# A change to a kernel

A Trainium2 kernel in Tile. Each change is traced through the code before it is run; then its result is given, and at the end why.

## The inputs

From the reference program:

~~~python
D_MODEL = 1024
BATCH = 1
SEQ = 2048
DEPTH = 2
N_A_LAYERS = DEPTH // 2
N_B_LAYERS = DEPTH - N_A_LAYERS
GLA_HEADS = 4
GLA_KEY_DIM = D_MODEL // 2
GLA_VAL_DIM = D_MODEL
GLA_HEAD_K = GLA_KEY_DIM // GLA_HEADS
GLA_HEAD_V = GLA_VAL_DIM // GLA_HEADS
GLA_GATE_RANK = 16
GLA_GATE_NORMALIZER = 16.0
GLA_CHUNK = 64
GLA_SPLITS = [GLA_KEY_DIM, 2 * GLA_KEY_DIM, 2 * GLA_KEY_DIM + GLA_VAL_DIM, 2 * GLA_KEY_DIM + 2 * GLA_VAL_DIM]
GLA_IN_DIM = 2 * GLA_KEY_DIM + 2 * GLA_VAL_DIM + GLA_GATE_RANK
SB_HEADS = 16
SB_HEAD_DIM = D_MODEL // SB_HEADS
SB_WIDTH = SB_HEADS * SB_HEAD_DIM
SB_QBLOCK = 128
RMS_EPS = 1e-6
kernel_name = 'yoco_gla_stickbreaking_adaln'
_first_inputs = setup_inputs
_narrow_inputs = setup_inputs
~~~

The reference program's inputs, by name, type and shape:

~~~text
x: float32 [1, 2048, 1024]
c: float32 [1, 1024]
norm_gain: float32 [2, 1024]
w_ada: float32 [2, 1024, 3072]
b_ada: float32 [2, 3072]
gla_w_in: float32 [1, 1024, 3088]
gla_w_gk2: float32 [1, 16, 512]
gla_b_gk: float32 [1, 512]
gla_o_gain: float32 [1, 256]
gla_w_out: float32 [1, 1024, 1024]
kv_gain: float32 [1024]
kv_w_ada: float32 [1024, 2048]
kv_b_ada: float32 [2048]
w_kv: float32 [1024, 2048]
sb_w_in: float32 [1, 1024, 2048]
sb_w_out: float32 [1, 1024, 1024]
final_gain: float32 [1024]
~~~

## The kernel

This version passes the check below.

~~~python
from contextlib import ExitStack, nullcontext
import numpy as np
import concourse.bass as bass
import concourse.tile as tile
from concourse import mybir
from concourse._compat import with_exitstack
F32 = mybir.dt.float32
F32R = mybir.dt.float32r
AF = mybir.ActivationFunctionType
ALU = mybir.AluOpType
PSUM = bass.MemoryType.PSUM
DRAM = bass.MemoryType.DRAM
P = 128
D = 1024
KT = D // P
SEQ = 2048
TG = 512
NG = SEQ // TG
GH = 4
GV = 256
SBP = 8
EPS = 1e-6
GAINS = (("norm_gain", 16), ("kv_gain", 8), ("final_gain", 8), ("o_gain", 2))
VECS = GAINS + (("c", 8), ("b_ada", 48), ("kv_b_ada", 16), ("b_gk", 4))
GN = 16.0
QS = 128.0 ** -0.5
SCALE_B = 64.0 ** -0.5
@with_exitstack
def yoco_kernel(ctx: ExitStack, tc: tile.TileContext, I: dict, O: dict):
    nc = tc.nc
    cpool = ctx.enter_context(tc.tile_pool(name="cpool", bufs=1))
    act = ctx.enter_context(tc.tile_pool(name="act", bufs=12))
    wraw = ctx.enter_context(tc.tile_pool(name="wraw", bufs=3))
    wsp = ctx.enter_context(tc.tile_pool(name="wsp", bufs=10))
    m4 = ctx.enter_context(tc.tile_pool(name="m4", bufs=14))
    m2 = ctx.enter_context(tc.tile_pool(name="m2", bufs=22))
    pl = ctx.enter_context(tc.tile_pool(name="pl", bufs=4, space=PSUM))
    pz = ctx.enter_context(tc.tile_pool(name="pz", bufs=2, space=PSUM))
    pw = ctx.enter_context(tc.tile_pool(name="pw", bufs=2, space=PSUM))
    po = pl
    dram = ctx.enter_context(tc.tile_pool(name="dram", bufs=1, space=DRAM))
    def t2(name, dt=F32):
        return m2.tile([P, TG], dt, tag="m2", name=name)
    def t4(name, shape, dt=F32):
        return m4.tile(shape, dt, tag="m4", name=name)
    def tact(name):
        return act.tile([P, 2, TG], F32R, tag="act", name=name)
    def bank(pool, name):
        return pool.tile([P, 512], F32, tag=pool.name, name=name)
    PE, ACT, DVE = mybir.EngineType.PE, mybir.EngineType.Activation, mybir.EngineType.DVE
    ctx.enter_context(tc.manual_schedule(engines={PE}))
    ident = cpool.tile([P, P], F32, tag="ident", name="ident")
    nc.gpsimd.memset(ident, 1.0)
    nc.gpsimd.affine_select(ident, ident, pattern=[[-1, P]], compare_op=ALU.is_equal,
                            fill=0.0, base=0, channel_multiplier=1)
    mean_d = cpool.tile([P, P], F32, tag="mean_d", name="mean_d")
    nc.vector.memset(mean_d, 1.0 / D)
    mean_v = cpool.tile([P, P], F32, tag="mean_v", name="mean_v")
    nc.vector.memset(mean_v, 1.0 / GV)
    ones = cpool.tile([P, 1], F32, tag="ones", name="ones")
    nc.vector.memset(ones, 1.0)
    epsc = cpool.tile([P, 1], F32, tag="epsc", name="epsc")
    nc.vector.memset(epsc, EPS)
    vecs = cpool.tile([P, sum(n for _, n in VECS)], F32, tag="vecs", name="vecs")
    nc.sync.dma_start(vecs, I["vecs"])
    off, V = 0, {}
    for name, n in VECS:
        V[name] = vecs[:, off:off + n]
        off += n
    gains = vecs[:, 0:sum(n for _, n in GAINS)]
    nc.vector.tensor_scalar(gains, gains, -0.5, None, op0=ALU.mult)
    c_col, b_ada, norm_gain = V["c"], V["b_ada"], V["norm_gain"]
    kv_b_ada, kv_gain, final_gain = V["kv_b_ada"], V["kv_gain"], V["final_gain"]
    b_gk, o_gain = V["b_gk"], V["o_gain"]
    s_col = cpool.tile([P, KT], F32, tag="s_col", name="s_col")
    nc.scalar.activation(s_col, c_col, AF.Sigmoid)
    nc.vector.tensor_tensor(s_col, s_col, c_col, op=ALU.mult)
    mods = {}
    def load_half(name, src, hf):
        raw = wraw.tile([P, 4, 256], F32, tag="wraw", name=f"wr_{name}_{hf}")
        nc.sync.dma_start(raw, src[:, 4 * hf:4 * hf + 4, :])
        hi = wsp.tile([P, 4, 256], F32R, tag="wsp", name=f"wh_{name}_{hf}")
        lo = wsp.tile([P, 4, 256], F32R, tag="wsp", name=f"wl_{name}_{hf}")
        return raw, hi, lo
    def load_split(name, src):
        out = []
        for hf in range(2):
            raw, hi, lo = load_half(name, src, hf)
            nc.scalar.activation(hi, raw, AF.Copy)
            nc.vector.tensor_tensor(lo, raw, hi.bitcast(F32), op=ALU.subtract)
            out += [(hi[:, j], lo[:, j]) for j in range(4)]
        return out
    def load_scaled(name, src, out, a):
        for hf in range(2):
            raw, hi, lo = load_half(name, src, hf)
            out += [(hi[:, j], lo[:, j]) for j in range(4)]
            for j in range(4):
                kt = 4 * hf + j
                s = a[:, kt:kt + 1]
                with relaxed(100):
                    nc.scalar.activation(hi[:, j], raw[:, j], AF.Copy, scale=s)
                    nc.vector.scalar_tensor_tensor(lo[:, j], raw[:, j], s, hi[:, j].bitcast(F32),
                                                 op0=ALU.mult, op1=ALU.subtract)
                yield
    def mm3(out, w, blk, x, order=range(KT), first=True, last=True):
        end = len(order) - 1
        for i, kt in enumerate(order):
            hi, lo = w[kt]
            hi = hi[:, blk * P:(blk + 1) * P]
            lo = lo[:, blk * P:(blk + 1) * P]
            nc.tensor.matmul(out, hi, x[kt][0], start=first and i == 0, stop=False)
            nc.tensor.matmul(out, hi, x[kt][1], start=False, stop=False)
            nc.tensor.matmul(out, lo, x[kt][0], start=False, stop=last and i == end)
            yield
    def urgent():
        return tc.high_priority(offset=1000)
    def relaxed(n):
        return tc.high_priority(offset=-n) if n else nullcontext()
    def result(gen):
        while True:
            try:
                next(gen)
            except StopIteration as e:
                return e.value
    def run(gen):
        for _ in gen:
            pass
    def chain(*gens):
        for x in gens:
            yield from x
    def pause(n):
        for _ in range(n):
            yield
    def weave(main, *sides):
        for i, _ in enumerate(main):
            for gen, start, every in sides:
                if i >= start and (i - start) % every == 0:
                    next(gen, None)
    class Sumsq:
        def __init__(self, name, n=TG, later=0):
            self.name, self.n, self.acc = name, n, t2(f"ss_{name}")[:, 0:n]
            self.count, self.later = 0, later
        def add(self, x):
            i, self.count = self.count, self.count + 1
            with relaxed(self.later):
                if i == 0:
                    nc.scalar.activation(self.acc, x, AF.Square)
                else:
                    s = t2(f"sq_{self.name}_{i}")[:, 0:self.n]
                    nc.scalar.activation(s, x, AF.Square)
                    nc.vector.tensor_tensor(self.acc, self.acc, s, op=ALU.add)
    def sumsq_steps(name, xs, later=0):
        ss = Sumsq(name, later=later)
        for x in xs:
            ss.add(x)
            yield
        return ss.acc
    def rstd(name, sq, mean, n=TG):
        ms = bank(po, f"ms_{name}")[:, 0:n]
        sq = sq if isinstance(sq, list) else [sq]
        for i, x in enumerate(sq):
            nc.tensor.matmul(ms, mean, x, start=i == 0, stop=i == len(sq) - 1)
        r = t2(f"r_{name}")[:, 0:n]
        q = t2(f"rq_{name}")[:, 0:n]
        nc.scalar.activation(r, ms, AF.Ln, bias=epsc)
        nc.scalar.activation(r, r, AF.Exp, scale=-0.5)
        nc.scalar.activation(q, r, AF.Square)
        nc.vector.scalar_tensor_tensor(q, ms, epsc, q, op0=ALU.add, op1=ALU.mult)
        nc.vector.scalar_tensor_tensor(r, q, -3.0, r, op0=ALU.add, op1=ALU.mult)
        return r
    def split(hi, lo, src):
        nc.scalar.activation(hi, src, AF.Copy)
        nc.vector.tensor_tensor(lo, src, hi.bitcast(F32), op=ALU.subtract)
        return hi, lo
    def ada_rows(name, w, j, pool):
        acc = t4(f"aa_{name}_{j}", [P, D])
        for kt in range(KT):
            raw = pool.tile([P, D], F32, tag=pool.name, name=f"wa_{name}_{j}_{kt}")
            nc.sync.dma_start(raw, w[kt * P:(kt + 1) * P, j * D:(j + 1) * D])
            s = s_col[:, kt:kt + 1]
            if kt == 0:
                nc.vector.tensor_scalar(acc, raw, s, None, op0=ALU.mult)
            else:
                nc.vector.scalar_tensor_tensor(acc, raw, s, acc, op0=ALU.mult, op1=ALU.add)
            yield
        return acc
    def ada_sum(pc, acc):
        for f in range(8):
            nc.tensor.matmul(pc[:, f:f + 1], acc[:, f * P:(f + 1) * P], ones, start=True, stop=True)
    def new_cond(name, n):
        mods[name] = cpool.tile([P, 8 * n], F32, tag=f"cond_{name}", name=f"cond_{name}")
        return mods[name]
    def ada(name, w, b, j0, n):
        cond = new_cond(name, n)
        for j in range(n):
            acc = yield from ada_rows(name, w, j0 + j, wraw)
            for _ in range(3):
                yield
            pc = bank(po, f"pc_{name}_{j}")
            ada_sum(pc, acc)
            nc.vector.tensor_tensor(cond[:, 8 * j:8 * j + 8], pc[:, 0:8],
                                    b[:, 8 * (j0 + j):8 * (j0 + j) + 8], op=ALU.add)
            yield
    def modulation(name, gain, cond):
        a = cpool.tile([P, KT], F32, tag=f"a_{name}", name=f"a_{name}")
        nc.vector.scalar_tensor_tensor(a, cond[:, 8:16], 1.0, gain, op0=ALU.add, op1=ALU.mult)
        return a, cond[:, 0:8]
    x1_d = [dram.tile([P, KT, TG], F32, tag=f"x1_{g}", name=f"x1_{g}") for g in range(NG)]
    xn_d = [dram.tile([P, KT, 2, TG], F32, tag=f"xn_{g}", name=f"xn_{g}") for g in range(NG)]
    og_d = [dram.tile([P, SBP, TG], F32, tag=f"og_{g}", name=f"og_{g}") for g in range(NG)]
    def load_x(g, i, name="x"):
        t = t4(f"{name}_{g}_{i}", [P, 2, TG])
        nc.sync.dma_start(t, I["x"][g][:, 2 * i:2 * i + 2, :])
        return [t[:, 0], t[:, 1]]
    def normed_in(T):
        r = rstd(f"x{T.g}", T.ss, mean_d)
        yield
        yield
        for i in range(4):
            xs = load_x(T.g, i, "xx")
            for j in range(2):
                modulate(T, 2 * i + j, xs[j], r)
                yield
    def new_h(g, kt):
        name = f"h_{g}_{kt}"
        return tact(name) if kt < 4 else t4(name, [P, 2, TG], F32R)
    def modulate(T, kt, src, r):
        a, b = mods["l0m"]
        h = new_h(T.g, kt)
        xn = t2(f"xn_{T.g}_{kt}")
        nc.vector.tensor_tensor(xn, src, r, op=ALU.mult)
        nc.scalar.activation(xn, xn, AF.Identity, bias=b[:, kt:kt + 1], scale=a[:, kt:kt + 1])
        T.hs.append(split(h[:, 0], h[:, 1], xn))
    def start():
        T = start_group(0)
        w = I["w_ada"][0]
        rows = [ada_rows("l0", w, j, act) for j in range(2)]
        xs, sq = [], []
        for i in range(4):
            xs += load_x(0, i)
            for kt in (2 * i, 2 * i + 1):
                sq.append(t2(f"sq_x0_{kt}"))
                nc.scalar.activation(sq[kt], xs[kt], AF.Square)
        for _ in range(6):
            next(rows[0])
        r = rstd("x0", sq, mean_d)
        cond, pcs = new_cond("l0", 2), []
        for j in range(2):
            acc = result(rows[j])
            if j:
                gate_weights()
                ahead.append(next(blocks))
            pcs.append(bank(po, f"pc_l0_{j}"))
            ada_sum(pcs[j], acc)
        for j in range(2):
            cols = slice(8 * j, 8 * j + 8)
            nc.vector.tensor_tensor(cond[:, cols], pcs[j][:, 0:8], b_ada[:, cols], op=ALU.add)
        a, b = mods["l0m"] = modulation("l0", norm_gain[:, 0:8], cond)
        def scaled(kt):
            h = new_h(0, kt)
            xn = t2(f"xn_0_{kt}")
            nc.vector.scalar_tensor_tensor(xn, xs[kt], a[:, kt:kt + 1], r, op0=ALU.mult, op1=ALU.mult)
            nc.scalar.activation(h[:, 0], xn, AF.Identity, bias=b[:, kt:kt + 1])
            return h, xn
        ready = [scaled(0)]
        for kt in range(KT):
            if kt + 1 < KT:
                ready.append(scaled(kt + 1))
            h, xn = ready[kt]
            nc.vector.scalar_tensor_tensor(h[:, 1], xn, b[:, kt:kt + 1], h[:, 0].bitcast(F32),
                                           op0=ALU.add, op1=ALU.subtract)
            T.hs.append((h[:, 0], h[:, 1]))
        return T
    masks = cpool.tile([P, 2, TG], mybir.dt.bfloat16, tag="masks", name="masks")
    nc.gpsimd.memset(masks, 1.0)
    nc.gpsimd.memset(masks[:, 0].rearrange("p (c t) -> p c t", t=64)[:, :, 0:1], 0.0)
    nc.gpsimd.memset(masks[:, 1].rearrange("p (c t) -> p c t", t=128)[:, :, 0:1], 0.0)
    states = [t4(f"state{i}", [P, GH, GV]) for i in range(2)]
    nc.gpsimd.memset(states[0], 0.0)
    lrw = cpool.tile([P, KT, 32], F32R, tag="lrw", name="lrw")
    gk2 = cpool.tile([96, 512], F32R, tag="gk2", name="gk2")
    def gate_weights():
        raw = m2.tile([P, KT, 16], F32, tag="m2", name="lrw_raw")
        nc.sync.dma_start(raw, I["w_lr"])
        raw2 = m2.tile([96, 512], F32, tag="m2", name="gk2_raw")
        nc.sync.dma_start(raw2, I["w_gk2"])
        with urgent():
            nc.scalar.activation(lrw[:, :, 0:16], raw, AF.Copy)
            nc.vector.tensor_tensor(lrw[:, :, 16:32], raw, lrw[:, :, 0:16].bitcast(F32), op=ALU.subtract)
            nc.scalar.activation(gk2, raw2, AF.Copy)
            nc.vector.tensor_tensor(gk2[64:96], raw2[64:96], gk2[64:96].bitcast(F32), op=ALU.subtract)
    def gate_low_rank(T):
        pr = bank(po, f"plr_{T.g}")
        for kt in range(KT):
            nc.tensor.matmul(pr[0:32], lrw[:, kt], T.hs[kt][0], start=kt == 0, stop=False)
            nc.tensor.matmul(pr[0:32], lrw[:, kt], T.hs[kt][1], start=False, stop=kt == KT - 1)
            yield
        T.lr = t2(f"lr_{T.g}", F32R)
        with urgent():
            hi, lo, again = T.lr[0:32], T.lr[32:64], T.lr[64:96]
            nc.scalar.activation(hi, pr[0:32], AF.Copy)
            nc.scalar.activation(again, pr[0:32], AF.Copy)
            nc.vector.tensor_tensor(lo, pr[0:32], hi.bitcast(F32), op=ALU.subtract)
    def gate(T, h):
        n = f"{T.g}_{h}"
        u = bank(po, f"u_{n}")
        nc.tensor.matmul(u, gk2[:, h * P:(h + 1) * P], T.lr[0:96], start=True, stop=True)
        bg = b_gk[:, h:h + 1]
        gk = t2(f"gk_{n}")
        e = t2(f"e_{n}")
        nc.vector.tensor_scalar(gk, u, bg, 0.0, op0=ALU.add, op1=ALU.min)
        nc.scalar.activation(e, u, AF.Abs, bias=bg)
        nc.scalar.activation(e, e, AF.Exp, scale=-1.0)
        nc.scalar.activation(e, e, AF.Ln, bias=1.0)
        nc.vector.tensor_tensor(gk, gk, e, op=ALU.subtract)
        b64 = e
        b128 = t2(f"b128_{n}")
        b64c = b64.rearrange("p (c t) -> p c t", t=64)
        b128c = b128.rearrange("p (c t) -> p c t", t=128)
        nc.vector.tensor_tensor_scan(b64, masks[:, 0], gk, 0.0, ALU.mult, ALU.add)
        nc.vector.tensor_tensor_scan(b128, masks[:, 1], gk, 0.0, ALU.mult, ALU.add)
        bl = m2.tile([P, 8], F32, tag="bl", name=f"bl_{n}", bufs=2)
        nc.vector.tensor_scalar(bl[:, 0:4], b128c[:, :, 127], 1.0 / GN, None, op0=ALU.mult)
        nc.vector.tensor_scalar(bl[:, 4:8], b64c[:, 0::2, 63], 1.0 / GN, None, op0=ALU.mult)
        G = Piece()
        G.ke, G.kf, G.kn, G.qe, G.qf = gk, t2(f"kf_{n}"), t2(f"kn_{n}"), b64, b128
        nc.scalar.activation(G.ke, b64, AF.Exp, scale=-1.0 / GN)
        for s in range(4):
            nc.scalar.activation(G.kf[:, s * P:(s + 1) * P], b128[:, s * P:(s + 1) * P], AF.Exp,
                                 bias=bl[:, s:s + 1], scale=-1.0 / GN)
            nc.scalar.activation(G.kn[:, s * 64:(s + 1) * 64], b64c[:, 2 * s, :], AF.Exp,
                                 bias=bl[:, 4 + s:5 + s], scale=-1.0 / GN)
        nc.scalar.activation(G.qe, b64, AF.Exp, scale=1.0 / GN)
        nc.scalar.activation(G.qf, b128, AF.Exp, scale=1.0 / GN)
        G.dec = m2.tile([P, 4], F32, tag="dec", name=f"dec_{n}", bufs=3)
        nc.scalar.activation(G.dec, bl[:, 0:4], AF.Exp)
        T.G[h] = G
    def qkv(T, h):
        n = f"{T.g}_{h}"
        wv = next_weight()
        v = t4(f"v_{n}", [P, 4, GV])
        for half in range(2):
            pv = bank(pl, f"pv_{n}_{half}")
            steps = [(kt, s) for s in range(2) for kt in range(KT)]
            if T.g == h == half == 0:
                steps.sort()
            for i, (kt, s) in enumerate(steps):
                o = pv[:, s * GV:(s + 1) * GV]
                hi, lo = wv[kt]
                t0 = (2 * half + s) * P
                xh, xl = T.hs[kt][0][:, t0:t0 + P], T.hs[kt][1][:, t0:t0 + P]
                nc.tensor.matmul(o, xh, hi, start=i == 0, stop=False)
                nc.tensor.matmul(o, xh, lo, start=False, stop=False)
                nc.tensor.matmul(o, xl, hi, start=False, stop=i == len(steps) - 1)
                if i % 2:
                    yield
            with urgent():
                nc.scalar.activation(v[:, 2 * half:2 * half + 2], pv, AF.Copy)
        wkq = next_weight()
        G = T.G[h]
        G.v = v
        pk = bank(pl, f"pk_{n}")
        yield from mm3(pk, wkq, 0, T.hs)
        with urgent():
            nc.vector.tensor_tensor(G.ke, pk, G.ke, op=ALU.mult)
            kn = G.kn[:, 0:256].rearrange("p (c t) -> p c t", t=64)
            nc.vector.tensor_tensor(kn, pk.rearrange("p (c t) -> p c t", t=64)[:, 0::2, :], kn, op=ALU.mult)
            nc.vector.tensor_tensor(G.kf, pk, G.kf, op=ALU.mult)
        pq = bank(pl, f"pq_{n}")
        yield from mm3(pq, wkq, 1, T.hs)
        with urgent():
            nc.vector.scalar_tensor_tensor(G.qe, pq, QS, G.qe, op0=ALU.mult, op1=ALU.mult)
            nc.vector.scalar_tensor_tensor(G.qf, pq, QS, G.qf, op0=ALU.mult, op1=ALU.mult)
    def gla(T, h):
        n = f"{T.g}_{h}"
        G = T.G.pop(h)
        psc = bank(pw, f"psc_{n}")
        for s in range(4):
            c0 = s * P
            nc.tensor.matmul(psc[:, c0:c0 + P], G.ke[:, c0:c0 + P], G.qe[:, c0:c0 + P], start=True, stop=True)
            nc.tensor.matmul(psc[0:64, c0 + 64:c0 + P], G.kn[:, s * 64:(s + 1) * 64],
                             G.qe[:, c0 + 64:c0 + P], start=True, stop=True)
            yield
        sc = t2(f"sc_{n}")
        with urgent():
            nc.scalar.activation(sc, psc, AF.Copy)
        sc3 = sc.rearrange("p (c t) -> p c t", t=P)
        nc.gpsimd.affine_select(sc3, sc3, pattern=[[0, 4], [1, P]], compare_op=ALU.is_ge,
                                fill=0.0, base=0, channel_multiplier=-1)
        pkt = bank(pw, f"pkt_{n}")
        for s in range(4):
            nc.tensor.transpose(pkt[:, s * P:(s + 1) * P], G.kf[:, s * P:(s + 1) * P], ident)
        kft = t2(f"kft_{n}")
        with urgent():
            nc.vector.tensor_copy(kft, pkt)
        for _ in range(6):
            yield
        pos = [bank(pz, f"po_{n}_{v2}") for v2 in range(2)]
        old, new = states[T.g % 2][:, h], states[(T.g + 1) % 2][:, h]
        part = t4(f"st_{n}", [P, 3, GV])
        st = [old] + [part[:, i] for i in range(3)] + [new]
        for s in range(4):
            cols = slice(s * P, (s + 1) * P)
            for v2 in range(2):
                nc.tensor.matmul(pos[v2][:, cols], G.v[:, s, v2 * P:(v2 + 1) * P], sc[:, cols],
                                 start=s == 0, stop=False)
            if s % 2 == 0:
                pst = bank(pw, f"pst_{n}_{s}")
            inc = [pst[:, i * GV:(i + 1) * GV] for i in range(2)]
            nc.tensor.matmul(inc[s % 2], kft[:, cols], G.v[:, s], start=True, stop=True)
            if s % 2:
                with urgent():
                    for i in range(2):
                        j = s - 1 + i
                        nc.vector.scalar_tensor_tensor(st[j + 1], st[j], G.dec[:, j:j + 1], inc[i],
                                                       op0=ALU.mult, op1=ALU.add)
            yield
        for _ in range(8):
            yield
        for s in range(4):
            cols = slice(s * P, (s + 1) * P)
            for v2 in range(2):
                nc.tensor.matmul(pos[v2][:, cols], st[s][:, v2 * P:(v2 + 1) * P], G.qf[:, cols],
                                 start=False, stop=s == 3)
            yield
        with urgent():
            ss = result(sumsq_steps(f"o{n}", pos))
        for _ in range(5):
            yield
        r = rstd(f"o{n}", ss, mean_v)
        on = t4(f"on_{n}", [P, 2, TG])
        for v2 in range(2):
            nc.vector.scalar_tensor_tensor(on[:, v2], pos[v2], o_gain[:, v2:v2 + 1], r,
                                           op0=ALU.mult, op1=ALU.mult)
        T.on[h] = on
        yield
    def out_gate(T, h):
        n = f"{T.g}_{h}"
        wg = next_weight()
        for v2 in range(2):
            pg = bank(pl, f"pg_{n}_{v2}")
            yield from mm3(pg, wg, v2, T.hs)
            sg = t2(f"sg_{n}_{v2}")
            nc.scalar.activation(sg, pg, AF.Sigmoid)
            nc.vector.tensor_tensor(sg, pg, sg, op=ALU.mult)
            T.sg[h, v2] = sg
    def gated(T, h):
        on = T.on.pop(h)
        for v2 in range(2):
            sg = T.sg.pop((h, v2))
            nc.vector.tensor_tensor(sg, on[:, v2], sg, op=ALU.mult)
            og = tact(f"og_{T.g}_{h}_{v2}")
            T.og.append(split(og[:, 0], og[:, 1], sg))
    def out_proj(T):
        g = T.g
        gt = mods["g0"]
        T.x1 = []
        for fp in range(4):
            w = next_weight()
            x1 = t4(f"x1_{g}_{fp}", [P, 2, TG])
            nc.sync.dma_start(x1, I["x"][g][:, 2 * fp:2 * fp + 2, :])
            py = [bank(pl, f"py_{g}_{2 * fp + j}") for j in range(2)]
            for hf in range(2) if fp == 0 else ():
                for j in range(2):
                    yield from mm3(py[j], w, j, T.og, range(4 * hf, 4 * hf + 4), hf == 0, hf == 1)
            for j in range(2):
                f = 2 * fp + j
                if fp:
                    yield from mm3(py[j], w, j, T.og)
                with relaxed(100):
                    nc.vector.scalar_tensor_tensor(x1[:, j], py[j], gt[:, f:f + 1], x1[:, j],
                                                 op0=ALU.mult, op1=ALU.add)
                T.x1.append(x1[:, j])
            nc.sync.dma_start(x1_d[g][:, 2 * fp:2 * fp + 2, :], x1)
    def normed_out(T):
        g = T.g
        ss = yield from sumsq_steps(f"y{g}", T.x1, 100)
        for _ in range(10):
            yield
        r = rstd(f"y{g}", ss, mean_d)
        for f in range(KT):
            nc.vector.tensor_tensor(T.x1[f], T.x1[f], r, op=ALU.mult)
            xn = tact(f"x1n_{g}_{f}")
            split(xn[:, 0], xn[:, 1], T.x1[f])
            nc.sync.dma_start(xn_d[g][:, f], xn.bitcast(F32))
            yield
    class Piece:
        pass
    def start_group(g):
        T = Piece()
        T.g, T.hs, T.G, T.on, T.sg, T.og = g, [], {}, {}, {}, []
        return T
    def squares_in(T):
        T.ss = yield from sumsq_steps(f"x{T.g}", (x for i in range(4) for x in load_x(T.g, i)))
    def call(f, *a):
        f(*a)
        yield
    def weight_blocks():
        for g in range(NG):
            seq = [("v", 0), ("kq", 0), ("v", 1), ("kq", 1), ("v", 2), ("kq", 2), ("g", 0),
                   ("v", 3), ("kq", 3), ("g", 1), ("g", 2), ("g", 3)] + [("out0", i) for i in range(4)]
            for kind, i in seq:
                yield load_split(f"{kind}{g}_{i}", I["w_" + kind][i])
    blocks = weight_blocks()
    ahead = []
    def next_weight():
        if not ahead:
            ahead.append(next(blocks))
        w = ahead.pop()
        n = next(blocks, None)
        if n is not None:
            ahead.append(n)
        return w
    sides = []
    def spawn(gen, delay=0, every=1):
        sides.append([gen, delay, every])
        return gen
    def play(main):
        for _ in main:
            for f in list(sides):
                if f[1] > 0:
                    f[1] -= 1
                else:
                    f[1] = f[2] - 1
                    try:
                        next(f[0])
                    except StopIteration:
                        sides.remove(f)
    def heads(T):
        for h in range(GH):
            while T.ready <= h:
                yield
            yield from gla(T, h)
    def gates(T):
        for h in range(GH):
            while h not in T.on or (h, 1) not in T.sg:
                yield
            gated(T, h)
            yield
    def is_ready(T):
        T.ready += 1
        yield
    biases = cpool.tile([P, 4 * SBP], F32, tag="biases", name="biases")
    def bias_sums(i):
        which, m = (("w_kv", "kvm"), ("w_qg", "l1m"))[i]
        b = mods[m][1]
        def total(p, acc):
            pb = bank(po, f"pb_{i}_{p}")[:, 0:2 * P]
            for j in range(2):
                nc.tensor.transpose(pb[:, j * P:(j + 1) * P], acc[:, j * P:(j + 1) * P], ident)
            at = 4 * p + 2 * i
            nc.vector.tensor_reduce(biases[:, at:at + 2], pb.rearrange("p (j t) -> p j t", j=2),
                                    axis=mybir.AxisListType.X, op=ALU.add)
        def load(p, hf):
            raw = wsp.tile([P, 4, 256], F32R, tag="wsp", name=f"wb_{i}_{p}_{hf}").bitcast(F32)
            nc.sync.dma_start(raw, I[which][p][:, 4 * hf:4 * hf + 4, :])
            return raw
        seq = [(p, hf) for p in range(SBP) for hf in range(2)]
        raw, before = load(*seq[0]), None
        for n, (p, hf) in enumerate(seq):
            yield
            if hf == 0:
                acc = t2(f"bs_{i}_{p}")[:, 0:2 * P]
            with relaxed(200):
                for j in range(4):
                    kt = 4 * hf + j
                    s = b[:, kt:kt + 1]
                    if kt == 0:
                        nc.vector.tensor_scalar(acc, raw[:, j], s, None, op0=ALU.mult)
                    else:
                        nc.vector.scalar_tensor_tensor(acc, raw[:, j], s, acc, op0=ALU.mult, op1=ALU.add)
            if hf == 0 and before:
                total(*before)
            before = p, acc
            if n + 1 < len(seq):
                raw = load(*seq[n + 1])
        yield
        total(*before)
    def layer0():
        with tc.manual_schedule(engines={PE, ACT, DVE, mybir.EngineType.SP}):
            T = start()
        after = iter(())
        slow = ada("g0", I["w_ada"][0], b_ada, 2, 1)
        for g in range(NG):
            T.ready = 0
            first = qkv(T, 0)
            for _ in gate_low_rank(T):
                if g == 0:
                    next(first)
            spawn(slow, 1, 9)
            spawn(call(gate, T, 0), 3)
            spawn(after, 10, 2)
            extra = spawn(bias_sums(g - 2), 10, 12) if g > 1 else iter(())
            mix, gat = spawn(heads(T)), spawn(gates(T))
            N = start_group(g + 1) if g + 1 < NG else None
            for h, g_h in ((0, ()), (1, ()), (2, (0,)), (3, (1, 2, 3))):
                if h + 1 < GH:
                    spawn(call(gate, T, h + 1), 14)
                yield from first if h == 0 else qkv(T, h)
                spawn(is_ready(T), 6)
                for i in g_h:
                    if i == 2 and N:
                        spawn(squares_in(N), 8, 1)
                    yield from out_gate(T, i)
            run(mix)
            run(gat)
            into = normed_in(N) if N else prepare_pair(0)
            spawn(into, 2, 4 if N else 3)
            yield from out_proj(T)
            run(into)
            run(slow)
            run(extra)
            after = normed_out(T)
            if g == 0:
                slow = ada("kv", I["kv_w_ada"], kv_b_ada, 0, 2)
            if g == 1:
                mods["kvm"] = modulation("kv", kv_gain, mods["kv"])
                slow = ada("l1", I["w_ada"][1], b_ada[:, 24:48], 0, 3)
            if g == 2:
                mods["l1m"] = modulation("l1", norm_gain[:, 8:16], mods["l1"])
                mods["g1"] = mods["l1"][:, 16:24]
            T = N
        last.append(after)
    A, B = slice(0, 64), slice(64, 128)
    def new_weights(p):
        W = Piece()
        W.w = {}
        return W
    def pair_weights(p, W, i):
        which, m = (("w_kv", "kvm"), ("w_qg", "l1m"))[i]
        W.w[which] = []
        return load_scaled(f"{which}{p}", I[which][p], W.w[which], mods[m][0])
    def pair_bias(p, i):
        at = 4 * p + 2 * i
        return biases[:, at:at + 1], biases[:, at + 1:at + 2]
    LIN_STEPS = 4 * KT + 1
    def pair_linear(p, g, W, Ls):
        L = Piece()
        prev = Ls[g - 1] if g else None
        Ls.append(L)
        xs = []
        for kt in range(KT):
            x = tact(f"xb_{p}_{g}_{kt}")
            nc.sync.dma_start(x.bitcast(F32), xn_d[g][:, kt])
            xs.append((x[:, 0], x[:, 1]))
        n = f"{p}_{g}"
        pv = bank(pl, f"lv_{n}")
        yield from mm3(pv, W.w["w_kv"], 1, xs)
        bk, bv = pair_bias(p, 0)
        vt = t2(f"vt_{n}")
        nc.scalar.activation(vt, pv, AF.Identity, bias=bv)
        L.last = m2.tile([P, 1], F32, tag="vlast", name=f"vl_{n}", bufs=2)
        nc.gpsimd.tensor_copy(L.last, vt[:, TG - 1:TG])
        dv = t2(f"dv_{n}")
        nc.vector.tensor_tensor(dv[:, 1:], vt[:, 0:TG - 1], vt[:, 1:], op=ALU.subtract)
        if prev is None:
            nc.gpsimd.tensor_scalar(dv[:, 0:1], vt[:, 0:1], -1.0, None, op0=ALU.mult)
        else:
            nc.gpsimd.tensor_tensor(dv[:, 0:1], prev.last, vt[:, 0:1], op=ALU.subtract)
        pk = bank(pl, f"lk_{n}")
        yield from mm3(pk, W.w["w_kv"], 0, xs)
        L.k = t4(f"k_{n}", [P, 2, TG], F32R)
        nc.scalar.activation(L.k[A, 0], pk[A], AF.Identity, bias=bk[A])
        nc.scalar.activation(L.k[B, 1], pk[B], AF.Identity, bias=bk[B])
        nc.vector.scalar_tensor_tensor(L.k[B, 0], pk[A], bk[A], L.k[A, 0].bitcast(F32),
                                       op0=ALU.add, op1=ALU.subtract)
        nc.vector.scalar_tensor_tensor(L.k[A, 1], pk[B], bk[B], L.k[B, 1].bitcast(F32),
                                       op0=ALU.add, op1=ALU.subtract)
        pq = bank(pl, f"lq_{n}")
        yield from mm3(pq, W.w["w_qg"], 0, xs)
        bq, bgt = pair_bias(p, 1)
        L.q = t4(f"q_{n}", [P, 2, TG], F32R)
        L.ql = [t2(f"ql{h}_{n}", F32R) for h in range(2)]
        nc.scalar.activation(L.q[A, 0], pq[A], AF.Identity, bias=bq[A])
        nc.scalar.activation(L.q[B, 1], pq[B], AF.Identity, bias=bq[B])
        nc.vector.scalar_tensor_tensor(L.ql[0][A], pq[A], bq[A], L.q[A, 0].bitcast(F32),
                                       op0=ALU.add, op1=ALU.subtract)
        nc.vector.scalar_tensor_tensor(L.ql[1][B], pq[B], bq[B], L.q[B, 1].bitcast(F32),
                                       op0=ALU.add, op1=ALU.subtract)
        for x in (L.q[:, 0], L.q[:, 1]), L.ql:
            nc.sync.dma_start(x[0][B].bitcast(F32), x[0][A].bitcast(F32))
            nc.sync.dma_start(x[1][A].bitcast(F32), x[1][B].bitcast(F32))
        pg = bank(pl, f"lg_{n}")
        for i, _ in enumerate(mm3(pg, W.w["w_qg"], 1, xs)):
            yield
            if i == 5:
                pd = bank(pl, f"pd_{n}")
                for s in range(4):
                    nc.tensor.transpose(pd[:, s * P:(s + 1) * P], dv[:, s * P:(s + 1) * P], ident)
                L.v = t4(f"v2_{n}", [P, 4, 2, 2, 64], F32R)
                pd4 = pd.rearrange("p (s h d) -> p s h d", s=4, h=2)
                nc.scalar.activation(L.v[:, :, :, 0], pd4, AF.Copy)
                nc.vector.tensor_tensor(L.v[:, :, :, 1], pd4, L.v[:, :, :, 0].bitcast(F32), op=ALU.subtract)
        L.g = t2(f"g_{n}")
        nc.scalar.activation(L.g, pg, AF.Sigmoid, bias=bgt)
        nc.vector.scalar_tensor_tensor(L.g, pg, bgt, L.g, op0=ALU.add, op1=ALU.mult)
    class Unit:
        def __init__(self, p, g, h, c, Ls, before):
            self.p, self.g, self.h, self.c = p, g, h, c
            self.Ls, self.before = Ls, before
            self.diag = c == g
            self.n = f"{p}_{g}_{h}_{c}"
            self.S, self.split = [], []
        def scores(self, tb):
            L, h, diag = self.Ls[self.g], self.h, self.diag
            k = self.Ls[self.c].k
            w = (tb + 1) * P if diag else TG
            tcol = slice(tb * P, (tb + 1) * P)
            z = bank(pz, f"z_{self.n}_{tb}")[:, 0:w]
            nc.tensor.matmul(z, L.q[:, h, tcol], k[:, h, 0:w], start=True, stop=False)
            nc.tensor.matmul(z, L.ql[h][:, tcol], k[:, h, 0:w], start=False, stop=True)
            s_ = t2(f"S_{self.n}_{tb}")
            s = s_[:, 0:w]
            nc.scalar.activation(s, z, AF.Sigmoid, scale=-SCALE_B)
            if diag:
                nc.gpsimd.affine_select(s[:, w - P:], s[:, w - P:], pattern=[[-1, P]],
                                        compare_op=ALU.is_gt, fill=1.0, base=0, channel_multiplier=1)
            nc.vector.tensor_tensor_scan(s[:, ::-1], s[:, ::-1], s[:, ::-1],
                                       1.0 if diag else self.before.S[tb][:, 0:1], ALU.mult, ALU.min)
            self.S.append(s_)
        def turn(self, sb):
            t0 = sb if self.diag else 0
            pt = bank(pw, f"pt_{self.n}_{sb}")
            for tb in range(t0, 4):
                nc.tensor.transpose(pt[:, tb * P:(tb + 1) * P], self.S[tb][:, sb * P:(sb + 1) * P], ident)
            hi = t2(f"sh_{self.n}_{sb}", F32R)[:, t0 * P:]
            lo = t2(f"sl_{self.n}_{sb}", F32R)[:, t0 * P:]
            nc.scalar.activation(hi, pt[:, t0 * P:], AF.Copy, bias=-1.0)
            nc.vector.scalar_tensor_tensor(lo, pt[:, t0 * P:], -1.0, hi.bitcast(F32),
                                           op0=ALU.add, op1=ALU.subtract)
            self.split.append((hi, lo))
        def values(self, sb):
            if self.diag and sb == 0:
                self.o = bank(po, f"o_{self.n}")
            elif sb == 0:
                self.o = self.before.o
            t0 = sb if self.diag else 0
            o = self.o[:, t0 * P:]
            v = self.Ls[self.c].v[:, sb, self.h].rearrange("p a d -> p (a d)")
            hi, lo = self.split[sb]
            nc.tensor.matmul(o, v, hi, start=self.diag and sb == 0, stop=False)
            nc.tensor.matmul(o, v, lo, start=False, stop=self.c == 0 and sb == 3)
            if self.c == 0 and sb == 3:
                self.finish()
        def finish(self):
            p, g, h = self.p, self.g, self.h
            L = self.Ls[g]
            mine = slice(64 * h, 64 * h + 64)
            other = slice(64 - 64 * h, 128 - 64 * h)
            if h == 0:
                L.o = t2(f"oB_{p}_{g}")
            tmp = t2(f"ot_{p}_{g}_{h}")
            nc.scalar.activation(tmp[mine], self.o[other], AF.Copy)
            nc.vector.tensor_tensor(L.o[mine], self.o[mine], tmp[mine], op=ALU.add)
            if h == 1:
                nc.vector.tensor_tensor(L.o, L.o, L.g, op=ALU.mult)
                if p < SBP - 1:
                    nc.sync.dma_start(og_d[g][:, p], L.o)
                else:
                    last_ogs[g][p] = split(t2(f"ogh_{g}", F32R), t2(f"ogl_{g}", F32R), L.o)
    FINAL_STEPS = 8 * KT
    last_ogs = {g: {} for g in range(NG)}
    def final_inputs(g):
        for i in range(SBP - 1):
            name = f"ogs_{g}_{i}"
            og = tact(name) if g % 2 == 0 or i < 5 else t4(name, [P, 2, TG], F32R)
            raw = og[:, 1].bitcast(F32)
            nc.sync.dma_start(raw, og_d[g][:, i, :])
            with relaxed(50):
                last_ogs[g][i] = split(og[:, 0], og[:, 1], raw)
            yield
    def final(g, t0=0, n=TG):
        gt = mods["g1"]
        cols = slice(t0, t0 + n)
        ogs = [tuple(x[:, cols] for x in last_ogs[g][i]) for i in range(SBP)]
        name = f"{g}_{t0}"
        x2s = []
        ss = Sumsq(f"f{name}", n)
        ahead = [load_split(f"f{name}_0", I["w_out1"][0])]
        for fp in range(4):
            w = ahead.pop()
            if fp < 3:
                ahead.append(load_split(f"f{name}_{fp + 1}", I["w_out1"][fp + 1]))
            x2 = t4(f"x2_{name}_{fp}", [P, 2, TG])[:, :, 0:n]
            nc.sync.dma_start(x2, x1_d[g][:, 2 * fp:2 * fp + 2, cols])
            pys = [bank(pl, f"pf_{name}_{2 * fp + j}")[:, 0:n] for j in range(2)]
            for hf in range(2):
                for j in range(2):
                    yield from mm3(pys[j], w, j, ogs, range(4 * hf, 4 * hf + 4), hf == 0, hf == 1)
            for j in range(2):
                f = 2 * fp + j
                with relaxed(100):
                    nc.vector.scalar_tensor_tensor(x2[:, j], pys[j], gt[:, f:f + 1], x2[:, j],
                                                   op0=ALU.mult, op1=ALU.add)
                x2s.append(x2[:, j])
                ss.add(x2[:, j])
        r = rstd(f"f{name}", ss.acc, mean_d, n)
        for f in range(KT):
            with relaxed(400):
                nc.vector.scalar_tensor_tensor(x2s[f], x2s[f], final_gain[:, f:f + 1], r,
                                               op0=ALU.mult, op1=ALU.mult)
            nc.sync.dma_start(O["y"][g][:, f, cols], x2s[f])
    LAG_T, LAG_V = 5, 2
    AHEAD = (0.1, 0.0, 0.15, 0.6)
    Ws = {}
    def prepare_pair(p):
        Ws[p] = new_weights(p)
        for i in range(2):
            yield from pair_weights(p, Ws[p], i)
    def layer1(after):
        Ls = {p: [] for p in range(SBP)}
        weave(pair_linear(0, 0, Ws[0], Ls[0]), (after, 0, 2))
        turns, values = [], []
        def final_all():
            seq = [final(g) for g in range(NG - 1)]
            seq += [final(NG - 1, i * TG // 2, TG // 2) for i in range(2)]
            for i, gen in enumerate(seq):
                ahead = final_inputs(i + 1) if i + 1 < NG else iter(())
                if i == 0:
                    yield from final_inputs(0)
                for j in range(FINAL_STEPS):
                    next(gen)
                    if i and j == (8 if i < 4 else 14):
                        run(seq[i - 1])
                    if j >= 32 and j % 4 == 0:
                        next(ahead, None)
                    yield
                run(ahead)
            run(seq[-1])
        finals = final_all()
        def step(gens, at):
            for f in gens:
                gen, n, f0, f1 = f[:4]
                want = min(n, int(n * (at - f0) / (f1 - f0) + 1e-6))
                while f[4] < want:
                    next(gen, None)
                    f[4] += 1
        def projections():
            for p in range(SBP):
                for g in range(NG):
                    side, start, every = iter(()), 0, 2
                    if g == 0:
                        if p == 0:
                            continue
                        side = pair_weights(p, Ws[p], 1)
                    elif g == NG - 1 and p + 1 < SBP:
                        Ws[p + 1] = new_weights(p + 1)
                        side, start = pair_weights(p + 1, Ws[p + 1], 0), LIN_STEPS // 2
                    for i, _ in enumerate(pair_linear(p, g, Ws[p], Ls[p])):
                        if i >= start and (i - start) % every == 0:
                            next(side, None)
                        yield
                    run(side)
                    yield
        stream = projections()
        made = [0]
        def project(n):
            while made[0] < n and next(stream, 0) is None:
                made[0] += 1
        for p in range(SBP):
            for g in range(NG):
                units = []
                for h in range(2):
                    before = None
                    for c in range(g, -1, -1):
                        before = Unit(p, g, h, c, Ls[p], before)
                        units.append(before)
                fill = [[after, 26, 0, 1, 0]] if p == 0 and g < 2 else []
                if p == SBP - 1 and g + 1 == NG:
                    fill.append([finals, FINAL_STEPS + SBP - 1, 0, 1.0, 0])
                n0, n1 = made[0], int(LIN_STEPS * (NG * p + g + 1 + AHEAD[g]))
                steps = [(u, j) for u in units for j in range(4)]
                def go(at):
                    step(fill, at)
                    project(n0 + int(at * (n1 - n0) + 1e-6))
                for i, (u, j) in enumerate(steps):
                    u.scores(j)
                    turns.append((u, j))
                    go((i + 0.7) / len(steps))
                    if len(values) > LAG_V:
                        v = values.pop(0)
                        v[0].values(v[1])
                    go((i + 1) / len(steps))
                    if len(turns) > LAG_T:
                        t = turns.pop(0)
                        t[0].turn(t[1])
                        values.append(t)
                project(LIN_STEPS * (NG * p + g + 1))
                for f in fill:
                    if f[0] is not finals and (f[0] is not after or g):
                        run(f[0])
        while turns or values:
            for _ in range(3):
                next(finals)
            if turns:
                t = turns.pop(0)
                t[0].turn(t[1])
                values.append(t)
            for _ in range(3):
                next(finals)
            if len(values) > (LAG_V if turns else 0):
                v = values.pop(0)
                v[0].values(v[1])
        run(finals)
    last = []
    play(layer0())
    layer1(last[0])
def _col(a):
    a = np.asarray(a).reshape(-1)
    return np.ascontiguousarray(a.reshape(-1, P).T)
def _blocks(w, n):
    w = np.asarray(w)
    return np.ascontiguousarray(w.reshape(KT, P, w.shape[1] // n, n).transpose(2, 1, 0, 3))
def _pair(a, b, n=P):
    return np.ascontiguousarray(np.concatenate([_blocks(a, n), _blocks(b, n)], axis=3))
def layout(inp):
    inp = {k: np.asarray(v) for k, v in inp.items()}
    wi = inp["gla_w_in"][0]
    kd = 512
    return {
        "x": np.ascontiguousarray(inp["x"][0].reshape(NG, TG, KT, P).transpose(0, 3, 2, 1)),
        "vecs": np.concatenate([_col(inp[{"b_gk": "gla_b_gk", "o_gain": "gla_o_gain"}.get(name, name)])
                                for name, _ in VECS], axis=1),
        "w_ada": inp["w_ada"],
        "kv_w_ada": inp["kv_w_ada"],
        "w_kq": _pair(wi[:, kd:2 * kd], wi[:, 0:kd]),
        "w_v": _blocks(wi[:, 2 * kd:2 * kd + D], 256),
        "w_g": _blocks(wi[:, 2 * kd + D:2 * kd + 2 * D], 256),
        "w_lr": _blocks(wi[:, 2 * kd + 2 * D:], 16)[0],
        "w_gk2": np.tile(inp["gla_w_gk2"][0], (6, 1)),
        "w_out0": _blocks(inp["gla_w_out"][0], 256),
        "w_kv": _pair(inp["w_kv"][:, :D], inp["w_kv"][:, D:]),
        "w_qg": _pair(inp["sb_w_in"][0][:, :D], inp["sb_w_in"][0][:, D:]),
        "w_out1": _blocks(inp["sb_w_out"][0], 256),
    }
def kernel(**inputs):
    import concourse.bacc as _bacc
    from concourse.bass_utils import run_bass_kernel_spmd as _run
    nc = _bacc.Bacc("TRN2", target_bir_lowering=False, num_devices=1)
    arrays, I = {}, {}
    for name, a in layout(inputs).items():
        arrays[f"in_{name}_dram"] = a = np.ascontiguousarray(a)
        I[name] = nc.dram_tensor(f"in_{name}_dram", a.shape, mybir.dt.from_np(a.dtype), kind="ExternalInput").ap()
    O = {"y": nc.dram_tensor("out_y_dram", (NG, P, KT, TG), F32, kind="ExternalOutput").ap()}
    with tile.TileContext(nc) as tc:
        yoco_kernel(tc, I, O)
    r = _run(nc, [arrays], core_ids=[0])
    y = r.results[0]["out_y_dram"]
    return np.ascontiguousarray(y.transpose(0, 3, 2, 1).reshape(1, SEQ, D))
~~~

## The check

Each version is built for the chip and then run in the instruction-level simulator with its race detector on. The run must end, and the outputs must be finite and agree with the reference within bounds. A version can fail by a data race, a semaphore race, a deadlock, NaN or inf, wrong values, a read of memory that it has not written, or a refusal by the build. The simulator fills memory that was never written with NaN and refuses most reads of bytes that still belong to an earlier tile. Tile gives a tile its slot at its first write; tiles of one tag take their slots in the order in which the code first writes them, while other ready work may be reordered; a deadlock over slots is found when the kernel is built.

## Change 1, to the kernel above

~~~diff
--- before.py
+++ after.py
@@ -1,3 +1,4 @@
+import itertools
 from contextlib import ExitStack, nullcontext
 import numpy as np
 import concourse.bass as bass
@@ -270,6 +271,7 @@
             nc.vector.scalar_tensor_tensor(h[:, 1], xn, b[:, kt:kt + 1], h[:, 0].bitcast(F32),
                                            op0=ALU.add, op1=ALU.subtract)
             T.hs.append((h[:, 0], h[:, 1]))
+        ahead.append(next(blocks))
         return T
     masks = cpool.tile([P, 2, TG], mybir.dt.bfloat16, tag="masks", name="masks")
     nc.gpsimd.memset(masks, 1.0)
@@ -506,10 +508,9 @@
     def next_weight():
         if not ahead:
             ahead.append(next(blocks))
-        w = ahead.pop()
-        n = next(blocks, None)
-        if n is not None:
-            ahead.append(n)
+        w = ahead.pop(0)
+        if not ahead:
+            ahead.extend(itertools.islice(blocks, 1))
         return w
     sides = []
     def spawn(gen, delay=0, every=1):
@@ -590,7 +591,7 @@
             spawn(slow, 1, 9)
             spawn(call(gate, T, 0), 3)
             spawn(after, 10, 2)
-            extra = spawn(bias_sums(g - 2), 10, 12) if g > 1 else iter(())
+            extra = spawn(bias_sums(g - 2), 60, 11) if g > 1 else iter(())
             mix, gat = spawn(heads(T)), spawn(gates(T))
             N = start_group(g + 1) if g + 1 < NG else None
             for h, g_h in ((0, ()), (1, ()), (2, (0,)), (3, (1, 2, 3))):
~~~

### Trace

1. Diff, in order.
 a. `import itertools`: a host name only.
 b. `ahead.append(next(blocks))` at the end of `start()`: a second weight block is loaded (2 `wraw` tiles, 4 `wsp` tiles).
 c. `next_weight`: `pop(0)`, and a refill only when `ahead` is empty.
 d. `spawn(bias_sums(g - 2), 60, 11)` replaces `10, 12`: the timing of one `wsp` tile per load, `m2` accumulators, a `pl` bank and PE transposes.

2. Hunks b and c by hand. `start()` leaves `ahead` = [v0, kq0]. Call 1 takes v0; `ahead` still holds kq0, so there is no refill. Call 2 takes kq0 and loads v1. Call 3 takes v1 and loads kq1. From call 2 on this matches the old sequence, so only kq0 moves earlier. At the end `islice` yields nothing and `ahead` stays empty, which is harmless because the 64 requests equal the 64 blocks.

3. Can the early kq0 block `start()`? `wsp`: 4 + 4 = 8 of 10. `wraw`: v0 takes two slots, kq0 half 0 the third, and kq0 half 1 takes the slot that v0 half 0's ACT copy and DVE subtract free. Both were issued earlier in the manually ordered section. No cycle there.

4. Hunk d, readiness: `bias_sums(0)` reads `mods["kvm"]`, set at the end of g=1, and `bias_sums(1)` reads `mods["l1m"]`, set at the end of g=2. Both exist before the first step, and `run(extra)` completes any remainder.

5. Trip counts for g=3. `qkv` yields 8+8 for v and 8+8 for kq, so 32 per head, 128 in all. `out_gate` yields 16, four times: 64. `out_proj` therefore begins at trip 192 and runs 64 trips; call these o=0..63. Bias step k runs at 60+11k. Step 0 loads tile 0; step k processes tile k-1 and loads tile k; step 17 runs the last `total`. So b12 loads at trip 192 (o=0), b13 at o=11, b14 at o=22, b15 at o=33; b15 is processed at o=44, and the `total` for pair 7 is placed on PE at trip 247, o=55. Under the old numbers b15 was loaded at 190, before `out_proj`, and the last `total` stood at 214.

6. Other `wsp` users in that window. `into` is `prepare_pair(0)`, spawned `2, 3`, stepping at o=2+3k, with a new half (hi, lo) every four steps: K0 at o=2, K1 at 14, K2 at 26, K3 at 38. Those tiles are read by `pair_linear` in layer 1, so they stay live. Output blocks: A0 in use, A1 loaded at o=0, A2 at o=16, A3 at o=32.

7. Does the 10-slot queue drain? In first-write order:
 - A0, A1 and b12 hold 9; K0 enters when b12 is released by DVE: 10.
 - b13 enters after A0's first half ends at o=7; K1 follows once b13 is consumed.
 - A2 half 0 uses A0's second half (free after o=15); A2 half 1 waits for A1 half 0, last read at o=16+8+3=27. The PE instructions up to there need no later `wsp` tile.
 - b14 and K2 use A1's second half, free after o=31, with b14 returned by DVE.
 - Live now: K0, K1, K2 = 6, A2 = 4.
 - A3 half 0 waits for A2 half 0, until o=43; the `total` for pair 6 at o=33 needs only tiles through b13, so PE gets there. A3 half 1 enters after o=47.
 - Live now: K0–K2 = 6 and A3 = 4, all ten slots.

8. b15 is next, ahead of K3. The K tiles are not freed before layer 1. A3 half 0 is last read at fp=3, j=1, kt=3: o=48+8+3=59; half 1 later still. So b15's DMA waits for PE to pass o=59. PE is in `manual_schedule(engines={PE})`, so its order is code order, and the `total(*before)` transposes at o=55 precede the o=56 matmuls. They read `acc`, whose second half sums `raw` from b15. PE at o=55 waits for b15, and b15 waits for PE at o=59: a closed cycle.

9. Could b15 get a slot earlier? A3 is first written by `load_split` at o=32, before `load(7, 1)` at o=33, and first writes of one tag keep code order. `relaxed(...)` priorities do not change that. The four-trip margin leaves the cycle closed.

10. At g=2 `into` is `normed_in`, which takes no `wsp` tile, so the same shift is harmless there.

11. Weighing: the weight look-ahead is sound. The delayed bias stream meets persistent pair weights at g=3 and fixes a slot cycle regardless of timing. The forecast is a deadlock, found while the kernel is built.

Verdict before the run: it deadlocks (chance of passing: 5 in 100).

### Result

The version deadlocked.

~~~text
DeadlockException: Deadlock detected!
Tile xb_0_0_4_8110 (needed by I-8111, InstDMACopy from kernel.py::645) is waiting for a slot of tag 'act' of pool 'act' (bufs=12); all of that tag's slots are held by og_3_0_0_7188, og_3_0_1_7192, og_3_1_0_7550, og_3_1_1_7554, og_3_2_0_7661, og_3_2_1_7665, og_3_3_0_7749, og_3_3_1_7753, xb_0_0_0_8102, xb_0_0_1_8104, xb_0_0_2_8106, xb_0_0_3_8108.
Tile wb_1_7_1_7978 (needed by I-7979, InstDMACopy from kernel.py::557) is waiting for a slot of tag 'wsp' of pool 'wsp' (bufs=10); all of that tag's slots are held by wh_out03_3_0_7947, wh_out03_3_1_7953, wh_w_kv0_0_7789, wh_w_kv0_1_7848, wh_w_qg0_0_7922, wl_out03_3_0_7948, wl_out03_3_1_7954, wl_w_kv0_0_7790, wl_w_kv0_1_7849, wl_w_qg0_0_7923.
Tile wr_w_qg1_0_9609 (needed by I-9610, InstDMACopy from kernel.py::82) is waiting for a slot of tag 'wraw' of pool 'wraw' (bufs=3); all of that tag's slots are held by wr_w_kv1_0_9299, wr_w_kv1_1_9444, wr_w_qg0_1_7997.
If the tiles on a line above must be live at the same time, raise bufs= for their tag or give some of them another tag.
  line 946, in kernel: with tile.TileContext(nc) as tc:
~~~

## Why change 1 failed

Another version passed the same check. Against the failing version:

~~~diff
--- before.py
+++ after.py
@@ -591,7 +591,7 @@
             spawn(slow, 1, 9)
             spawn(call(gate, T, 0), 3)
             spawn(after, 10, 2)
-            extra = spawn(bias_sums(g - 2), 60, 11) if g > 1 else iter(())
+            extra = spawn(bias_sums(g - 2), 40, 9) if g > 1 else iter(())
             mix, gat = spawn(heads(T)), spawn(gates(T))
             N = start_group(g + 1) if g + 1 < NG else None
             for h, g_h in ((0, ()), (1, ()), (2, (0,)), (3, (1, 2, 3))):
~~~

The `wsp` line of the message is the cause. At g=3, `spawn(bias_sums(g - 2), 60, 11)` puts the load of the last bias tile, `wb_1_7_1`, at trip 60+11·15=225. That is trip 33 of `out_proj`, which starts at trip 192. By then the code has requested `out03_3` (trip 32) and `w_kv0_0`, `w_kv0_1`, `w_qg0_0` (trips 2, 14, 26), and first writes of one tag keep code order. The four `out03_3` tiles and the six pair tiles fill bufs=10, as printed.

The pair tiles are last read in layer 1. The first `out03_3` half is last read at trip 59. Yet `total(*before)` for pair 7 stands on PE at trip 60+11·17=247, which is 55, and its transposes need `acc`, which needs `wb_1_7_1`. PE is under `manual_schedule`, so trip 59 cannot overtake trip 55: the cycle closes.

The `act` and `wraw` lines fit consequences: `og_3` stays held by the stalled `out_proj`, and `wr_w_qg0_1` waits for `wsp` tiles behind `wb_1_7_1`.

With `40, 9` the last load falls at trip 175, before `next_weight` of the last `out_gate` requests `out03_0` (at 176), and the last `total` at 193, trip 1 of `out_proj`. That cures the cycle.

The rule is the stated first-write order of a tag; the counts come from the code.

On a chip. The build stops while the instructions are being ordered, so no program exists and nothing reaches a chip.

The trace in hindsight. The forecast was right. Steps 5 to 8 decided it: the load of `wb_1_7_1` at trip 33, all ten slots taken by three pair halves and `out03_3`, and `total` at 55 ahead of the read at 59. The message prints exactly those ten holders. Step 9, that nothing lets the tile in earlier, is confirmed by the build. The doubt of steps 2 and 3 about the earlier `kq0` block and the new `next_weight` is settled for the check: the passing version keeps both. Step 10's claim about g=2 fits the message, whose only bias tile is `wb_1_7_1`.

To carry over. When a side stream's start or stride is moved, recompute the trip of its last tile request and of its last instruction on a manually ordered engine. Then check that the tiles of the same tag requested before it can be released by instructions standing earlier on that engine.
